# A change to a kernel

A Trainium2 kernel in raw Bass. Each change is traced through the code before it is run; then its result is given, and at the end why.

## The inputs

From the reference program:

~~~python
D_MODEL = 1024
BATCH = 1
SEQ = 128
DEPTH = 1
DEC_BATCH = 1
DEC_SEQ = 512
PAST_LEN = 128
GRID_W = 64
N_FOUR_GROUPS = 4
FOUR_GROUP = 128
FOUR_W = N_FOUR_GROUPS * FOUR_GROUP
N_HEADS = 4
HEAD_K = 128
HEAD_V = 128
HGRN_K_W = N_HEADS * HEAD_K
HGRN_V_W = N_HEADS * HEAD_V
D_FF = 2816
CHUNK = 32
N_MOD = 9
EPS = 1e-6
IN_COLS = FOUR_W + 3 * HGRN_K_W + 2 * HGRN_V_W + 2 * D_MODEL
kernel_name = "hybrid_fnet_hgrn2_macaron_diffusion_step"
_drawn_inputs = setup_inputs
def setup_inputs(seed: int = 0) -> dict:
    key = jax.random.key(seed)
    ks = jax.random.split(key, 17)
    n = jax.random.normal
    f32 = jnp.float32
    return {
        "x_prompt": n(ks[0], (BATCH, SEQ, D_MODEL), f32),
        "x_sample": n(ks[1], (DEC_BATCH, DEC_SEQ, D_MODEL), f32),
        "state_hgrn": 0.5 * n(ks[2], (DEC_BATCH, DEPTH, 2, N_HEADS, HEAD_K, HEAD_V), f32),
        "c": n(ks[3], (DEC_BATCH, D_MODEL), f32),
        "c_ctx": n(ks[4], (D_MODEL,), f32),
        "w_mod": 0.5 * D_MODEL ** -0.5 * n(ks[5], (DEPTH, D_MODEL, N_MOD * D_MODEL), f32),
        "b_mod": 0.01 * n(ks[6], (DEPTH, N_MOD * D_MODEL), f32),
        "norm_pre": 1.0 + 0.05 * n(ks[7], (DEPTH, 3, D_MODEL), f32),
        "norm_post": 1.0 + 0.05 * n(ks[8], (DEPTH, 3, D_MODEL), f32),
        "ffn_w_in": D_MODEL ** -0.5 * n(ks[9], (DEPTH, 2, D_MODEL, 2 * D_FF), f32),
        "ffn_w_out": D_FF ** -0.5 * n(ks[10], (DEPTH, 2, D_FF, D_MODEL), f32),
        "w_in": D_MODEL ** -0.5 * n(ks[11], (DEPTH, D_MODEL, IN_COLS), f32),
        "w_four": FOUR_W ** -0.5 * n(ks[12], (DEPTH, FOUR_W, D_MODEL), f32),
        "hgrn_gain": 1.0 + 0.05 * n(ks[13], (DEPTH, HGRN_V_W), f32),
        "w_hgrn": HGRN_V_W ** -0.5 * n(ks[14], (DEPTH, HGRN_V_W, D_MODEL), f32),
        "w_out": D_MODEL ** -0.5 * n(ks[15], (DEPTH, D_MODEL, D_MODEL), f32),
        "lb_logits": 0.5 * n(ks[16], (DEPTH + 1, 2, HGRN_K_W), f32),
    }
def setup_inputs(seed=0):
    import zlib
    import numpy as np
    out = dict(_drawn_inputs(seed))
    spreads = {}
    factors = {'state_hgrn': 8.0, 'norm_post': 3.451, 'hgrn_gain': 6.248}
    for name, (base, spread) in spreads.items():
        noise = np.random.default_rng([zlib.crc32(name.encode()), seed]).standard_normal(out[name].shape)
        drawn = base * np.exp(spread * noise) if base else spread * noise
        out[name] = __import__('jax').numpy.asarray(drawn.astype(out[name].dtype))
    for name, factor in factors.items():
        out[name] = (out[name] * factor).astype(out[name].dtype)
    return out
~~~

## The kernel

This version passes the check below. Parts that the changes do not touch are left out, as marked.

~~~python
import concourse.bass as bass
from concourse import mybir
P = 128
D = 1024
KT = D // P
CTX, LAT = 128, 512
T = CTX + LAT
HALF = T // 2
QT = T // 4
NCH = T // P
DFF = 2816
FT = DFF // P
# ... lines 13 to 22 left out
ALU = mybir.AluOpType
GROUP = ((0, 1, 2), (3, 4))
G_COLS = ((0, 384), (384, 640))
EARLY_PAIRS = 4
KEEP = [6, 7, 8, 9, 10]
STAGES = [
    ("in0", 2 * FT, [0, 1, 2, 11] + [0, 1, 2] * 14, False),
    ("out0A", FT, [1, 2, 0, 3], False), ("out0B", FT, [0, 4, 5, 1, 2], False),
    ("vuA", 8, [6, 1, 7, 2, 8, 0, 9, 10], False), ("vuB", 8, [6, 1, 7, 2, 8, 0, 9, 10], True),
    ("heads", 4 * NH, [1, 2, 0], False),
    ("merge", 3 * KT, [2, 0, 1], False),
    ("woA", KT, KEEP[:3] + [2, 0, 1] + KEEP[3:], False),
    ("woB", KT, KEEP[:3] + [2, 0, 1] + KEEP[3:], True),
    ("in1A", 2 * EARLY_PAIRS, KEEP[:2] + [2, 0, 1] + KEEP[2:], False),
    ("in1B", 2 * EARLY_PAIRS, KEEP[:2] + [2, 0, 1] + KEEP[2:], True),
    ("in1", 2 * (FT - EARLY_PAIRS), [2, 0, 1], False),
# ... lines 39 to 45 stand in the diff
MERGE += [("br", n) for n in range(EARLY_GATES)]
MERGE += [(kind, n) for n in range(EARLY_GATES, KT) for kind in ("ga", "gb", "br")]
# ... lines 48 to 53 stand in the diff
NLAT = 8 * HB
NF = NLAT + CTX
def plan():
    base, buf, free, order, need, fresh = {}, [], [], [], [], []
    held, landed = {}, {}
    for name, count, ring, again in STAGES:
        base[name] = len(buf)
        for n in range(count):
            i = len(buf)
            s = ring[n % len(ring)]
            buf.append(s)
            if again:
                free.append(None)
                order.append(order[i - count])
                need.append(None)
            else:
# ... lines 70 to 77 left out
    half = FT // 2
# ... lines 79 to 85 left out
    for n, after in ((0, branch), (1, branch), (2, branch), (6, base["woA"] - 1), (7, base["woA"] - 1)):
        free[base["woA"] + n] = after
    for n, after in ((0, base["woA"]), (1, base["woA"] + 1)) + tuple((n, base["in1A"] - 1) for n in (5, 6, 7)):
        free[base["in1A"] + n] = after
    return base, buf, free, order, need, fresh
def hybrid_step_kernel(nc, x_prompt, x_sample, state_hgrn, c, c_ctx, w_mod, b_mod, norm_pre, norm_post,
                       ffn_w_in, ffn_w_out, w_in, w_four, hgrn_gain, w_hgrn, w_out, lb_logits,
                       t_const, t_dft, t_mask, y_prompt, y_sample, new_state):
    BASE, BUF, FREE, ORDER, NEED, FRESH = plan()
# ... lines 95 to 97 left out
    top = [(nc.sbuf_base + 31) // 32 * 32]
    def place(name, shape, dtype, at=None):
        size = mybir.dt.size(dtype)
        for n in shape[1:]:
            size *= n
        if at is None:
            at = top[0]
            top[0] = (at + size + 31) // 32 * 32
        return nc.alloc_sbuf_tensor_at(name, shape, dtype, offset=at)
    XTOK = place("XTOK", [P, NCH, D], fp32)
    h_at = top[0]
    Hhi = place("Hhi", [P, KT, T], fp32r)
    Hlo = place("Hlo", [P, KT, T], fp32r)
    YB = place("YB", [P, KT, T], fp32, at=h_at)
    HL32 = place("HL32", [P, KT, T], fp32, at=h_at + KT * TB)
    mid_at = top[0]
    Mhi = place("Mhi", [P, FT, T], fp32r)
    Mlo = place("Mlo", [P, FT, T], fp32r)
    slab_at = [top[0] + 8192 * s for s in range(3)]
    top[0] += 3 * 8192
    TT = [place(f"TT{s}", [P, T], fp32) for s in (0, 1)]
    tt2_at = top[0]
# ... lines 120 to 125 stand in the diff
    VB = place("VB", [P, 36], fp32)
    MV = place("MV", [P, NMOD * KT, 2], fp32)
    Avec = place("Avec", [P, 3, KT, 2], fp32)
    Gvec = place("Gvec", [P, 3, KT, 2], fp32)
    LB = place("LB", [P, 5, 8], fp32)
# ... lines 131 to 136 stand in the diff
    def slab_buffer(name, at, row=P):
        step = KT * P * 4 if row == P else P * 4
        hi = place(f"{name}_hi", [P, KT, row], fp32r, at=at)
        lo = place(f"{name}_lo", [P, KT, row], fp32r, at=at + step)
        full = place(f"{name}_in", [P, KT, row], fp32, at=at + step)
        return hi[:, :, 0:P], lo[:, :, 0:P], full[:, :, 0:P]
    FIXED = [slab_buffer(f"W{s}", slab_at[s]) for s in range(3)]
    FIXED.append(slab_buffer("W3", h_at + KT * TB, T))
    FIXED += [slab_buffer(f"W{s}", tile_at(n), T) for s, n in ((4, FT + 4), (5, FT + 12))]
    KEPT = {
        "vuA": [slab_buffer(f"V{n}", tile_at(8) + 8192 * n) for n in range(5)],
        "woA": [slab_buffer(f"O{n}", at) for n, at in enumerate(
            (tile_at(20), tile_at(31), tile_at(31) + 8192, tile_at(24), tile_at(24) + 8192))],
        "in1A": [slab_buffer(f"I{n}", at) for n, at in enumerate(
            (tile_at(16), tile_at(38), tile_at(4), tile_at(4) + 8192, tile_at(4) + 2 * 8192))],
    }
    EXTRA = slab_buffer("W11", tile_at(14) - 8192)
    KEPT.update({"vuB": KEPT["vuA"], "woB": KEPT["woA"], "in1B": KEPT["in1A"]})
    W = []
    for name, count, _, _ in STAGES:
        W += [FIXED[s] if s < 6 else EXTRA if s == 11 else KEPT[name][s - 6] for s in BUF[len(W):len(W) + count]]
    JUNK = place("JUNK", [P, WIDE], fp32, at=tt2_at)
    GROW = place("GROW", [48, P], fp32, at=tt2_at)
    DFTS = place("DFTS", [P, 512], fp32, at=tt2_at)
    XH = place("XH", [P, KT, T], fp32, at=tile_at(0))
    rowsA = place("rowsA", [120, P], fp32, at=tile_at(8))
    rowsB = place("rowsB", [36, P], fp32, at=tile_at(8) + 512)
    modrow = [place(f"modrow{r}", [P, 512], fp32, at=tile_at(8) + 1024 + 2048 * r) for r in range(2)]
    late_at = [tile_at(MOD_LATE_FREE), tile_at(FT + MOD_LATE_FREE)]
    early_at = late_at[0] + 16384 + 2048
    modw = [place(f"modw{s}", [P, KT, 512], fp32, at=at)
            for s, at in enumerate((h_at + KT * TB, early_at, early_at + 16384, early_at + 2 * 16384))]
# ... lines 169 to 174 stand in the diff
    KD = place("KD", [P, 2, 2, T], fp32, at=tile_at(12))
    FD = place("FD", [P, 2, 2, T], fp32, at=tile_at(16))
    GT = place("GT", [P, NH, T], fp32, at=tile_at(20))
    AT = place("AT", [P, T], fp32, at=tile_at(24))
    UM = place("UM", [P, 2, WIDE], fp32, at=tile_at(24))
    KX = [place(f"KX{n}", [P, T], fp32, at=tile_at(25 + n)) for n in range(2)]
    OSQ = place("OSQ", [P, T], fp32, at=tile_at(27))
    ATN = place("ATN", [P, NCH, 32], fp32, at=tile_at(27))
    KTOK = place("KTOK", [P, 8, P], fp32, at=tile_at(28))
    SV = place("SV", [P, 2, 4, P], fp32, at=tile_at(28) + 4096)
    SO = place("SO", [P, 2, P], fp32, at=tile_at(28) + 8192)
    vri_at = tile_at(28) + 9216
    VRI = place("VRI", [P, 2, NF], fp32, at=vri_at)
    YF = place("YF", [P, NH, T], fp32, at=vri_at + 2 * TB)
    dft_at = vri_at + 6 * TB
    DFTL = place("DFTL", [P, 8, 512], fp32, at=dft_at)
    SGA = [place(f"SGA{n}", [P, T], fp32, at=tile_at(4 + n)) for n in range(EARLY_GATES)]
    SGB = [place(f"SGB{n}", [P, T], fp32, at=at) for n, at in enumerate((tile_at(7), vri_at, vri_at + TB))]
    Yhi = [place(f"Yhi{g}", [P, T], fp32r, at=dft_at + g * TB) for g in range(NH)]
    Ylo = [place(f"Ylo{g}", [P, T], fp32r, at=at)
           for g, at in enumerate((dft_at + 4 * TB, dft_at + 5 * TB, tile_at(16), tile_at(18)))]
    Ohi = [place(f"Ohi{g}", [P, T], fp32r, at=tile_at(24 + g)) for g in range(NH)]
    Olo = [place(f"Olo{g}", [P, T], fp32r, at=tile_at(n)) for g, n in enumerate((28, 29, 30, 17))]
    MGhi = place("MGhi", [P, KT, T], fp32r, at=tile_at(0))
    MGlo = place("MGlo", [P, KT, T], fp32r, at=tile_at(8))
    g_rows = nc.dram_tensor("g_rows", [48, P], fp32, kind="Internal").ap()
    PP = [nc.alloc_psum_tensor(f"PP{n}", [P, 2, 512], fp32) for n in range(4)]
    def bank(n):
        return PP[n // 2][:, n % 2, :]
    def quads(ap):
        return ap.rearrange("p (a b) -> p a b", b=P)
    def halves(n):
        return PP[n][:, :, 0:HALF]
    def flat(n):
        return PP[n][:, :, :].rearrange("p a b -> p (a b)")
    def near(n):
        return PP[n][:, 0, 0:NCH * 32].rearrange("p (a b) -> p a b", b=32)
    def far(n):
        return PP[n][:, 0, 0:NCH * 64].rearrange("p (a b) -> p a b", b=64)
# ... lines 214 to 218 left out
    def sem(name):
        if name not in sems:
            sems[name] = nc.alloc_semaphore(name)
        return sems[name]
# ... lines 223 to 229 left out
    def out_slabs(b):
        return KT // 2 if b == 1 else FT // 2
# ... lines 232 to 239 left out
    def y_need(b, t, blk):
        grp = int(t > 2)
        if t in (2, 4):
            return slab_done, BASE[out_stage(b, grp)] + (blk + 1) * out_slabs(b)
        return sem("y_done"), b * 6 + ((2 * blk + t) if t < 3 else 4 + blk) + 1
    def t_banks(b):
        return (2, 3) if b == 1 else (6, 7)
    def cond(t):
        return int(t > 0)
    def gains_of(t):
        return HL32[:, :, 3 * P:4 * P] if t == 0 else HL32[:, :, 4 * P:5 * P]
    def level_ap(tensor, hd, first, tokens, h):
        base = tensor[:, 0, hd % 2, first:first + tokens]
        return bass.AP(base.tensor, base.offset,
                       [[4 * T, P], [2 * h, tokens // (2 * h)], [2 * T + h, 2], [1, h]])
    def early_bank(grp, j, u):
# ... lines 256 to 261 stand in the diff
    block = block_cm.__enter__()
    @block.sync
    def _(sp):
        sp.dma_start(ident[:, :], t_const).then_inc(sem("const_in"), 16)
        sp.dma_start(rowsA[0:72, :], b_mod.rearrange("l (r q) -> (l r) q", q=P)).then_inc(sem("rows_in"), 16)
        sp.dma_start(rowsA[72:96, :], norm_pre.rearrange("l s (r q) -> (l s r) q", q=P)).then_inc(sem("rows_in"), 16)
        sp.dma_start(rowsA[96:120, :], norm_post.rearrange("l s (r q) -> (l s r) q", q=P)).then_inc(sem("rows_in"), 16)
        sp.dma_start(rowsB[0:4, :], hgrn_gain.rearrange("l (r q) -> (l r) q", q=P)).then_inc(sem("rows_in"), 16)
        sp.dma_start(rowsB[4:20, :], lb_logits.rearrange("l d (r q) -> (l d r) q", q=P)).then_inc(sem("rows_in"), 16)
        sp.dma_start(rowsB[20:28, :], c.rearrange("l (r q) -> (l r) q", q=P)).then_inc(sem("rows_in"), 16)
        sp.dma_start(rowsB[28:36, :], c_ctx.rearrange("(r q) -> r q", q=P)).then_inc(sem("rows_in"), 16)
        sp.dma_start(XTOK[:, 0, :], x_prompt[0]).then_inc(sem("x_in0"), 16)
        for t in range(1, NCH):
            sp.dma_start(XTOK[:, t, :], x_sample[0, (t - 1) * P:t * P, :]).then_inc(sem(f"x_in{t}"), 16)
        wm = w_mod[0].rearrange("(k p) n -> p k n", p=P)
        def load_early_mod(i):
            n = MOD_ROUNDS[i // 2][i % 2]
            sp.dma_start(modw[i][:, :, :], wm[:, :, n * 512:(n + 1) * 512]).then_inc(sem(f"modw_in{i}"), 16)
        def load(i, k0, kn, src):
            if FREE[i] >= 0:
                sp.wait_ge(slab_done, FREE[i] + 1)
            sp.dma_start(W[i][2][:, k0:k0 + kn, :], src).then_inc(raw_full[BUF[i]], 16)
        def load_wide(i, w, k, first_col):
            if FREE[i] >= 0:
                sp.wait_ge(slab_done, FREE[i] + 1)
            s = BUF[i]
            for kk in range(2):
                sp.dma_start(W[i][2][:, 4 * kk:4 * kk + 4, :],
                             w[:, k + kk, first_col:first_col + WIDE].rearrange("p (b c) -> p b c", c=P))\
                    .then_inc(raw_full[s], 16)
        def load_mod(i):
            s = i % 2
            sp.dma_start(modl[s][:, :, :], wm[:, :, (MOD_EARLY + i) * 512:(MOD_EARLY + i + 1) * 512])\
                .then_inc(sem(f"modl_in{s}"), 16)
# ... lines 296 to 298 left out
        def load_gains(b):
            sp.wait_ge(sem("g_out"), 16)
            sp.wait_ge(slab_done, BASE[OUT_A[b]])
            for cnd in range(2):
                src = bass.AP(g_rows.tensor, g_rows.offset + (16 * b + cnd) * P, [[0, P], [2 * P, KT], [1, P]])
                sp.dma_start(gains_of(cnd), src).then_inc(sem("g_in"), 16)
            if b == 0:
                sp.dma_start(YB[:, 0:7, tile_cols(4)], t_mask).then_inc(sem("mask_in"), 16)
# ... lines 307 to 311 left out
                    load_gains(b)
                load_wide(i + m, w, 2 * (m % n), m // n * WIDE)
        w0 = ffn_w_in[0, 0].rearrange("(k p) n -> p k n", p=P)
        def load_in0(n):
            first_col = n // 2 * P + n % 2 * DFF
            load(n, 0, KT, w0[:, :, first_col:first_col + P])
        load_early_mod(0)
        load_early_mod(1)
        for n in range(3):
            load_in0(n)
        load_early_mod(2)
        load_early_mod(3)
        load_in0(3)
        load_mod(0)
        sp.wait_ge(sem("mod_mm"), MOD_EARLY)
        load_mod(1)
# ... lines 328 to 335 stand in the diff
        load_out(0, 0, wo0)
        load_out(0, 1, wo0)
        wi = w_in[0].rearrange("(k p) n -> p k n", p=P)
        for m in range(8):
            load_wide(BASE["vuA"] + m, wi, 2 * (m % 4), (W_IN_V, 0)[m // 4])
        sp.wait_ge(sem("y_ss"), y_seq(0, 4, 1) + 1)
        sp.dma_start(DFTS[:, :], t_dft[:, 0:512]).then_inc(sem("dft_in"), 16)
        sp.dma_start(DFTL[:, :, :], t_dft[:, 512:512 + 8 * 512].rearrange("p (a b) -> p a b", b=512))\
            .then_inc(sem("dft_in"), 16)
        for hd in range(NH):
            for m, first_col in enumerate((W_IN_Q, W_IN_ZF, W_IN_ZB, W_IN_G)):
                at = first_col + hd * P
                load(BASE["heads"] + 4 * hd + m, 0, KT, wi[:, :, at:at + P])
        w4 = w_four[0].rearrange("(k p) n -> p k n", p=P)
        wh = w_hgrn[0].rearrange("(k p) n -> p k n", p=P)
        for m, (kind, n) in enumerate(MERGE):
# ... lines 352 to 364 left out
        for j in range(EARLY_PAIRS, FT):
# ... lines 366 to 369 left out
        for t in range(NCH - 1):
            sp.wait_ge(sem("x_new"), 2 * NCH + t + 1)
            dst = y_prompt[0] if t == 0 else y_sample[0, (t - 1) * P:t * P, :]
            sp.dma_start(dst, XTOK[:, t, :]).then_inc(sem("y_out"), 16)
        for half in range(2):
            cols = slice(half * WIDE, half * WIDE + WIDE)
            sp.wait_ge(sem("x_last"), half + 1)
            sp.dma_start(y_sample[0, 3 * P:4 * P, cols], XTOK[:, 4, cols]).then_inc(sem("y_out"), 16)
        sp.wait_ge(sem("y_out"), 16 * (NCH + 1))
    @block.gpsimd
    def _(pool):
# ... lines 381 to 389 left out
        for n, i in enumerate(FRESH):
# ... lines 391 to 398 left out
    def _(pe):
        mm = nc.tensor.matmul
        def passes(i, hi, lo):
            return enumerate(((W[i][0], hi), (W[i][0], lo), (W[i][1], hi)))
# ... lines 403 to 408 left out
        def slab(i, outs, x, spans, k_of=range(KT), lead=True, tail=True):
            for n, k in enumerate(k_of):
                hi, lo = x[n]
                for a, (w, src) in passes(i, hi, lo):
                    for out, (c0, c1) in zip(outs, spans):
                        m = mm(out[:, 0:c1 - c0], w[:, k, :], src[:, c0:c1],
# ... lines 415 to 417 left out
        def both(n):
            return PP[n][:, 0, :], PP[n][:, 1, :]
        h_tiles = [(Hhi[:, k, :], Hlo[:, k, :]) for k in range(KT)]
        def wide(i, hi, lo, k, tiles, bank_of, lead, tail, done=None, used_up=True):
            slab_ready(i)
            for t in tiles:
                out = quads(bank(bank_of(t)))
                for kk in range(2):
                    wh, wl = (w[:, 4 * kk:4 * kk + 4, :] for w in W[i][0:2])
                    xh, xl = hi[:, k + kk, tile_cols(t)], lo[:, k + kk, tile_cols(t)]
                    mm(out, xh, wh, start=lead and kk == 0, stop=False)
                    mm(out, xh, wl, start=False, stop=False)
                    m = mm(out, xl, wh, start=False, stop=tail and kk == 1)
# ... lines 431 to 433 left out
                m.then_inc(slab_done, 1)
        def stat(src, pr, one):
            for q in range(4):
                m = mm(PP[pr][32 * q:32 * q + 32, 0, 0:QT], one[:, 0:32], src[:, q * QT:(q + 1) * QT],
                       start=True, stop=True)
            return m
        def spread(pr):
            for q in range(4):
                at = q % 2 * QT
                m = mm(PP[pr][:, q // 2, at:at + QT], SEL[:, q, :], RQ[:, :], start=True, stop=True)
            return m
        def transpose(out, in_):
            k = in_.shape[0]
            return nc.tensor.transpose(out, in_, ident[0:k, 0:k])
        pe.wait_ge(sem("const_in"), 16)
# ... lines 449 to 455 stand in the diff
                m = mm(PP[3][32 * q:32 * q + 32, 0, :], S2[:, k, 30 - 2 * i:62 - 2 * i], w[:, k, :],
                       start=first and k < 4, stop=k >= 4, skip_group_check=not first)
            m.then_inc(sem("mod_mm"), 1)
        def early_mod(i):
            pe.wait_ge(sem(f"modw_in{i}"), 16)
            pe.wait_ge(sem("silu_c"), 2)
            if i == 2:
                pe.wait_ge(sem("modrow"), 1)
            mod_slab(modw[i], i % 2, i % 2 == 0)
        def fold_mod(i, rows):
            pe.wait_ge(sem("modrow"), i + 1)
            for q in range(4):
                at = i * P + q * 32
                m = mm(PP[3][:, 1, at:at + 32], rows[:, q * P:(q + 1) * P], ident[:, P:P + 32],
                       start=True, stop=True)
# ... lines 471 to 545 left out
        def out_banks_free(b, grp, blk):
            if b != 1:
                if grp == 0 and blk == 1:
                    pe.wait_ge(sem("gate_ready"), FT if b == 0 else 2 * FT + EARLY_PAIRS)
                elif grp == 1 and blk == 0:
                    pe.wait_ge(sem("hid_ready"), FT if b == 0 else 2 * FT + EARLY_PAIRS)
# ... lines 552 to 568 left out
            if n:
                pe.wait_ge(sem("gate_ready"), n)
            slab(i, g_outs, h_tiles, spans).then_inc(slab_done, 1)
            slab_ready(i + 1)
            if n:
                pe.wait_ge(sem("hid_ready"), n)
            slab(i + 1, u_outs, h_tiles, spans).then_inc(slab_done, 1)
        def first_slab(n, ks):
            pe.wait_ge(sem("first_lo"), FIRST_LO.index((n, ks[-1] // 4)) + 1)
            for k in ks:
                pe.wait_ge(sem("h0_ready"), k + 1)
                hi, lo = h_tiles[k]
                for a, (w, src) in passes(n, hi, lo):
                    for half in range(2):
                        m = mm(PP[n][:, half, 0:HALF], w[:, k, :], src[:, half * HALF:(half + 1) * HALF],
                               start=k == 0 and a == 0, stop=k == KT - 1 and a == 2)
# ... lines 585 to 596 stand in the diff
        early_mod(2)
        early_mod(3)
        first_slab(2, (0,))
        fold_mod(1, modrow[1])
        first_slab(2, (1, 2, 3))
        for n in range(3):
            first_slab(n, range(KT // 2, KT))
        for j in range(1, FT):
            if j == 1:
                slab_ready(3)
                pe.wait_ge(sem("hid_ready"), 1)
                slab(3, both(1), h_tiles, SPAN2).then_inc(slab_done, 1)
                late_mods(3)
            else:
                slab_ready(2 * j)
                pe.wait_ge(sem("gate_ready"), j)
# ... lines 613 to 618 left out
            if j == MOD_LATE:
                fold_mod(2, modrowl)
            if j == MOD_LATE + 2:
                pe.wait_ge(sem("mod_set"), 2)
                transpose(PP[2][0:48, 0, 0:P], Gvec[:, :, :, :].rearrange("p a b c -> p (a b c)"))\
# ... lines 624 to 626 left out
        for grp, stage in enumerate(("vuA", "vuB")):
# ... lines 628 to 649 left out
        def diagonal(hd):
# ... lines 651 to 655 left out
            for ch in range(NCH):
                for q in range(4):
                    at = ch * P + 32 * q
                    m = mm(near(pair_of(hd, 0))[32 * q:32 * q + 32, ch, :], KX[0][:, at:at + 32],
                           QD[:, 0, hd % 2, at:at + 32], start=True, stop=True)
            m.then_inc(sem("lev_mm"), 1)
        def level(hd, lev):
# ... lines 663 to 673 left out
            for ch in range(NCH):
                if lev == 7:
                    for q in range(2):
                        at, other = ch * P + 64 * q, ch * P + 64 * (1 - q)
                        m = mm(far(pair_of(hd, lev))[64 * q:64 * q + 64, ch, :], KX[lev % 2][:, at:at + 64],
                               QD[:, 1 - q, hd % 2, other:other + 64], start=True, stop=True)
                    continue
                for q in range(4):
# ... lines 682 to 684 left out
                    m = mm(near(pair_of(hd, lev))[32 * q:32 * q + 32, ch, :], KX[lev % 2][:, at:at + 32],
                           queries, start=True, stop=True)
            m.then_inc(sem("lev_mm"), 1)
        def keys_to_tokens(hd):
            pe.wait_ge(sem("k_done"), 7 * hd + 7)
            pe.wait_ge(sem("at_done"), 7 * hd + 6)
            for e, (d, ch) in enumerate(KEYS):
                m = transpose(flat(pair_of(hd, 0))[:, e * P:(e + 1) * P], KD[:, d, hd % 2, tile_cols(ch)])
            m.then_inc(sem("kT"), 1)
        def key_values(hd):
            pe.wait_ge(sem("ktok"), hd + 1)
            pe.wait_ge(sem("at_done"), 7 * hd + 7)
            for e, (d, ch) in enumerate(KEYS):
                m = mm(flat(pair_of(hd, 1))[:, e * P:(e + 1) * P], KTOK[:, e, :], VT[:, ch, tile_cols(hd)],
                       start=True, stop=True)
            m.then_inc(sem("kv_mm"), 1)
        def outputs(hd):
            pe.wait_ge(sem("sv_done"), hd + 1)
            for ch in range(NCH):
                out = flat(pair_of(hd, 0))[:, tile_cols(ch)]
                m = mm(out, VT[:, ch, tile_cols(hd)], AT[:, tile_cols(ch)], start=True, stop=ch == 0)
                if ch:
                    mm(out, SV[:, 0, ch - 1, :], QD[:, 1, hd % 2, tile_cols(ch)], start=False, stop=False)
                    m = mm(out, SV[:, 1, 4 - ch, :], QD[:, 0, hd % 2, tile_cols(ch)], start=False, stop=True)
# ... lines 709 to 716 left out
        def positions(g, part):
# ... lines 718 to 721 left out
            out = PP[1][:, part, :]
            mm(out[:, NLAT:NF], UT[:, 0, tile_cols(g)], DFTS[:, 256 + part * P:256 + (part + 1) * P],
# ... lines 724 to 727 left out
            mm(grid[:, 0::4, :], UT[:, 1, tile_cols(g)], rows(0, 0, 4), start=True, stop=True)
            mm(grid[:, 2::4, :], UT[:, 2, tile_cols(g)], rows(0, 2, 4), start=True, stop=True)
            mm(grid[:, 1::2, :], UT[:, 3, tile_cols(g)], rows(0, 1, 2), start=True, stop=False)
            m = mm(grid[:, 1::2, :], UT[:, 4, tile_cols(g)], rows(1, 1, 2), start=False, stop=True)
            if part:
                m.then_inc(sem("v_ready"), 1)
        def channels(g):
            pe.wait_ge(sem("v_re"), g + 1)
            pe.wait_ge(sem("v_im"), g + 1)
            for part in range(2):
                m = mm(PP[1][:, part, 0:NF], DFTS[:, part * P:(part + 1) * P], VRI[:, part, :], start=True, stop=True)
# ... lines 739 to 803 left out
        for m, (kind, n) in enumerate(MERGE):
# ... lines 805 to 825 left out
        for j in range(EARLY_PAIRS):
# ... lines 827 to 829 left out
            for u in range(2):
# ... lines 831 to 835 left out
                elif j > 1:
                    pe.wait_ge(sem("hid_ready" if u else "gate_ready"), FT + j - 1)
# ... lines 838 to 841 left out
        for j in range(EARLY_PAIRS):
            for u in range(2):
                i = BASE["in1B"] + 2 * j + u
                slab_ready(i)
                if j > 1:
                    pe.wait_ge(sem("hid_ready" if u else "gate_ready"), FT + EARLY_PAIRS + j - 1)
                slab(i, (bank(early_bank(1, j, u)),), h_tiles, (G_COLS[1],)).then_inc(slab_done, 1)
        for j in range(EARLY_PAIRS, FT):
            ffn_pair(BASE["in1"] + 2 * (j - EARLY_PAIRS), FT + EARLY_PAIRS + j, both(0), both(1), SPAN2)
        out_group(2, 0, Mhi, Mlo, ("mid_lo", FT + EARLY_PAIRS))
# ... lines 852 to 854 left out
    def _(act):
# ... lines 856 to 862 left out
        def after_slab(i, lag=1):
            act.wait_ge(slab_done, i + 1)
            for _ in range(2):
                if prepared[0] < len(FRESH) and FREE[FRESH[prepared[0]]] <= i - lag:
# ... lines 867 to 872 left out
        A(VA[:, :], PP[2][:, 0, 0:120], ACT.Copy).then_inc(sem("vec_evac"), 1)
        A(VB[:, :], PP[2][:, 1, 0:36], ACT.Copy).then_inc(sem("vec_evac"), 1)
        act.wait_ge(sem("vec_evac"), 2)
        A(S2[:, :, 30], VB[:, 28:36], ACT.Silu).then_inc(sem("silu_c"), 1)
        A(S2[:, :, 31], VB[:, 20:28], ACT.Silu).then_inc(sem("silu_c"), 1)
# ... lines 878 to 890 left out
        def mod_rows(slabs, rows):
            act.wait_ge(sem("mod_mm"), slabs)
            A(rows[:, :], PP[3][:, 0, :], ACT.Copy).then_inc(sem("modrow"), 1)
# ... lines 894 to 898 left out
        mod_rows(2, modrow[0])
# ... lines 900 to 904 left out
        mod_rows(MOD_EARLY, modrow[1])
# ... lines 906 to 932 left out
        def h_high_half(b, t):
            act.wait_ge(sem("x_T"), b * NCH + t + 1)
            cnd = cond(t)
            for k in range(KT // 2, KT):
                m = A(HL32[:, k, tile_cols(t)], bank(t_banks(b)[1])[:, k % 4 * P:(k % 4 + 1) * P], ACT.Identity,
                      bias=MV[:, 3 * (b + 1) * KT + k, cnd:cnd + 1], scale=Avec[:, b + 1, k, cnd:cnd + 1])
# ... lines 939 to 1008 left out
                if m == 0:
                    y_std(b, 3)
                    y_std(b, 4)
                x_square(b, 3 + m)
                x_hat(b, 3 + m)
            elif m in (4, 6):
                h_high_half(b, {4: 3, 6: 4}[m])
                h_hi(b, {4: 3, 6: 4}[m])
        def gate_out(n, outs):
            if n:
                act.wait_ge(sem("hid_ready"), n)
            A(outs[0], outs[1], ACT.Silu).then_inc(sem("gate_ready"), 1)
        def hidden_hi(n, j, c0, c1):
            act.wait_ge(sem("hid_ready"), n + 1)
            A(Mhi[:, j, c0:c1], TT[1][:, c0:c1], ACT.Copy).then_inc(sem("mid_hi"), 1)
# ... lines 1024 to 1033 stand in the diff
                act.wait_ge(sem("g_rows"), 1)
                act.dma_start(g_rows, GROW[:, :]).then_inc(sem("g_out"), 16)
        act.wait_ge(sem("g_out"), 16)
        out_group(0, 0)
        out_group(0, 1)
        for grp, stage in enumerate(("vuA", "vuB")):
            for m in range(8):
                after_slab(BASE[stage] + m)
                if grp == 0:
                    second_steps(0, m)
                if m % 4 == 3:
                    blk = m // 4
                    at = (0, 3)[blk] if grp == 0 else (0, 2)[blk] - 3
                    for t in GROUP[grp]:
                        A((VT, UT)[blk][:, t, :], bank(at + t), ACT.Copy).then_inc(sem("vu_out"), 1)
        heads = BASE["heads"]
# ... lines 1050 to 1074 left out
        def token_keys(hd):
            act.wait_ge(sem("kT"), hd + 1)
            for b in range(2):
                m = A(KTOK[:, 4 * b:4 * b + 4, :], quads(PP[pair_of(hd, 0)][:, b, :]), ACT.Copy)
            m.then_inc(sem("ktok"), 1)
        def context_states(hd):
# ... lines 1081 to 1084 left out
            A(SO[:, :, :], PP[pr][:, :, 0:P], ACT.Copy).then_inc(sem("so_ready"), 1)
# ... lines 1086 to 1093 left out
        def output_std(hd):
            act.wait_ge(sem("o_stat"), hd + 1)
            A(RQ[:, :], PP[pair_of(hd, 1)][:, 0, 0:QT], ACT.Sqrt, bias=EPS, scale=float(D // P))\
                .then_inc(sem("o_std"), 1)
        def positions_re(g):
# ... lines 1099 to 1101 left out
            A(VRI[:, 0, :], PP[1][:, 0, 0:NF], ACT.Copy).then_inc(sem("v_re"), 1)
        def channels_im(g):
            act.wait_ge(sem("yf_ready"), g + 1)
            A(VRI[:, 0, :], PP[1][:, 1, 0:NF], ACT.Copy).then_inc(sem("im_moved"), 1)
# ... lines 1106 to 1147 left out
        for m, (n, pr) in enumerate(((0, 0), (0, 1), (1, 0))):
# ... lines 1149 to 1163 left out
        for m, (kind, n) in enumerate(MERGE):
# ... lines 1165 to 1172 left out
        for stage, grp in (("in1A", 0), ("in1B", 1)):
            c0, c1 = G_COLS[grp]
            for j in range(EARLY_PAIRS):
                n = FT + grp * EARLY_PAIRS + j
# ... lines 1177 to 1181 left out
                    h_high_half(1, 4)
                    h_hi(1, 4)
        for j in range(EARLY_PAIRS, FT):
            i = BASE["in1"] + 2 * (j - EARLY_PAIRS)
            after_slab(i)
            gate_out(FT + EARLY_PAIRS + j, (two(TT[0][:, :]), halves(0)))
            after_slab(i + 1)
            hidden_hi(FT + EARLY_PAIRS + j, j, 0, T)
        out_group(2, 0)
        out_group(2, 1)
    @block.vector
    def _(dve):
        V = nc.vector
        chain = [0]
        def link(ins):
            chain[0] += 1
# ... lines 1198 to 1208 stand in the diff
        V.tensor_tensor(LB[:, 2, :], VB[:, 12:20], LB[:, 0, :], ALU.subtract).then_inc(sem("lb_max"), 1)
        dve.wait_ge(sem("lb_exp"), 1)
        link(V.tensor_tensor(LB[:, 0, :], LB[:, 1, :], LB[:, 2, :], ALU.add))
        link(V.reciprocal(LB[:, 2, :], LB[:, 0, :]))
        link(V.tensor_tensor(LB[:, 3, :], LB[:, 1, :], LB[:, 2, :], ALU.mult))
        link(V.tensor_scalar(LB[:, 4, :], LB[:, 3, :], -1.0, 1.0, ALU.mult, ALU.add))
        dve.wait_ge(sem("x0_sd"), 1)
        V.reciprocal(ST[:, 7, :], ST[:, 6, :]).then_inc(sem("x0_r"), 1)
        for t in range(NCH):
            dve.wait_ge(sem("x0_T"), t + 1)
            V.tensor_copy(XH[:, :, tile_cols(t)], quads(flat(t % 3))).then_inc(sem("x0_feat"), 1)
        def mod_vectors(block_at, slabs):
            t0, step = 4 * slabs[0], 4 * (slabs[1] - slabs[0])
            span = slice(t0, 4 * slabs[-1] + 4)
            def groups(ap):
                return bass.AP(ap.tensor, ap.offset, [ap.ap[0], [step * ap.ap[1][0], len(slabs)], [ap.ap[1][0], 4]])
            for cnd in range(2):
                sums = PP[3][:, 1, block_at:block_at + P].rearrange("p (q i c) -> p i q c", q=4, c=2)
                link(V.tensor_tensor(groups(MV[:, span, cnd]), sums[:, 0:len(slabs), :, cnd], groups(VA[:, span]),
                                     ALU.add))
        def gains(b, pre_part, post_part, k0=0, k1=KT):
            for cnd in range(2):
                sc = MV[:, (3 * b + 1) * KT + k0:(3 * b + 1) * KT + k1, cnd]
                gt = MV[:, (3 * b + 2) * KT:(3 * b + 3) * KT, cnd]
                pre = VA[:, 72 + b * KT + k0:72 + b * KT + k1]
                post = VA[:, 96 + b * KT:96 + (b + 1) * KT]
                if pre_part:
                    link(V.scalar_tensor_tensor(Avec[:, b, k0:k1, cnd], sc, 1.0, pre, ALU.add, ALU.mult))
                if post_part:
                    link(V.scalar_tensor_tensor(Gvec[:, b, :, cnd], gt, 1.0 if b == 1 else 0.5, post,
                                                ALU.mult, ALU.mult))
        def first_affine(k):
            for cnd, t0, t1 in ((0, 0, CTX), (1, CTX, T)):
                m = V.tensor_scalar(HL32[:, k, t0:t1], XH[:, k, t0:t1], Avec[:, 0, k, cnd:cnd + 1],
                                    MV[:, k, cnd:cnd + 1], ALU.mult, ALU.add)
# ... lines 1244 to 1257 left out
        def y_gain(b, t, blk):
            dve.wait_ge(sem("g_in"), 32 * (b + 1))
            dve.wait_ge(sem("y_ss"), y_seq(b, t, blk) + 1)
            V.tensor_tensor(YB[:, 4 * blk:4 * blk + 4, tile_cols(t)], quads(bank(y_bank(b, t, blk))),
                            gains_of(t)[:, 4 * blk:4 * blk + 4, :], ALU.mult).then_inc(sem("y_g"), 1)
        def y_sum(b, t):
            dve.wait_ge(sem("y_ss"), y_seq(b, t, 1) + 1)
            V.tensor_tensor(ST[:, 2, t:t + 1], ST[:, 0, t:t + 1], ST[:, 1, t:t + 1], ALU.add)\
                .then_inc(sem("y_sum"), 1)
        def x_add(b, t):
            dve.wait_ge(sem("y_sd"), b * NCH + t + 1)
            link(V.reciprocal(ST[:, 4, t:t + 1], ST[:, 3, t:t + 1]))
            dve.wait_ge(sem("y_g"), y_seq(b, t, 1) + 1)
            V.scalar_tensor_tensor(quads(XTOK[:, t, :]), YB[:, :, tile_cols(t)], ST[:, 4, t:t + 1],
                                   quads(XTOK[:, t, :]), ALU.mult, ALU.add).then_inc(sem("x_new"), 1)
        def x_add_last():
            dve.wait_ge(sem("y_sd"), 3 * NCH)
            link(V.reciprocal(ST[:, 4, 4:5], ST[:, 3, 4:5]))
            dve.wait_ge(sem("y_g"), y_seq(2, 4, 1) + 1)
            for half in range(2):
                ks, cols = slice(4 * half, 4 * half + 4), slice(half * WIDE, half * WIDE + WIDE)
                V.scalar_tensor_tensor(quads(XTOK[:, 4, cols]), YB[:, ks, tile_cols(4)], ST[:, 4, 4:5],
                                       quads(XTOK[:, 4, cols]), ALU.mult, ALU.add).then_inc(sem("x_last"), 1)
# ... lines 1281 to 1283 left out
        def h_affine(b, t):
            dve.wait_ge(sem("x_T"), b * NCH + t + 1)
            cnd = cond(t)
            for k in range(KT // 2):
                m = V.tensor_scalar(HL32[:, k, tile_cols(t)], bank(t_banks(b)[0])[:, k * P:(k + 1) * P],
                                    Avec[:, b + 1, k, cnd:cnd + 1], MV[:, 3 * (b + 1) * KT + k, cnd:cnd + 1],
                                    ALU.mult, ALU.add)
# ... lines 1291 to 1346 left out
            else:
                y_gain(2, 3, 1)
                y_sum(2, 3)
                x_add(2, 3)
                y_sum(2, 4)
                y_gain(2, 4, 1)
                x_add_last()
        def hidden(n, j, c0, c1, u):
            dve.wait_ge(sem("gate_ready"), n + 1)
            if n:
                dve.wait_ge(sem("mid_hi"), n)
                dve.wait_ge(sem("mid_lo"), n)
            if c1 - c0 == T:
                V.tensor_tensor(two(TT[1][:, :]), two(TT[0][:, :]), u, ALU.mult).then_inc(sem("hid_ready"), 1)
            else:
                V.tensor_tensor(TT[1][:, c0:c1], TT[0][:, c0:c1], u, ALU.mult).then_inc(sem("hid_ready"), 1)
# ... lines 1363 to 1373 stand in the diff
                gains(2, True, True)
                V.memset(LB[:, 0, 0:1], 0.0).then_inc(sem("mod_set"), 2)
        dve.wait_ge(sem("mask_in"), 16)
        for q in range(4):
            part = slice(32 * q, 32 * q + 32)
            m = V.tensor_copy(near_mask[part, :, :], YB[part, 0:NEAR, 4 * P + 32 * q:4 * P + 32 * q + 32])
        link(m)
        first_group(0)
        x_scale(0, 3)
        x_scale(0, 4)
        h_affine(0, 3)
        h_low(0, 3)
        h_affine(0, 4)
        h_low(0, 4)
        def mix_tiles():
            dve.wait_ge(sem("vu_out"), 10)
            for a in range(2):
                V.tensor_tensor(UM[:, a, :], UT[:, 1 + a, :], UT[:, 3 + a, :], ALU.add)
                m = V.tensor_tensor(UT[:, 3 + a, :], UT[:, 1 + a, :], UT[:, 3 + a, :], ALU.subtract)
            link(m)
            V.tensor_tensor(UT[:, 1, :], UM[:, 0, :], UM[:, 1, :], ALU.add)
# ... lines 1395 to 1401 left out
        def gated(h, m, dst):
# ... lines 1403 to 1405 left out
            V.tensor_tensor(two(dst), two(TT[0][:, :]), halves(0), ALU.mult).then_inc(sem("tt0_free"), 1)
        def gate_and_keys(h, d):
            dve.wait_ge(sem("t_ready"), 4 * h + d + 2)
            at = d * NH + h
            link(V.tensor_scalar(FD[:, 1 - d, h % 2, :], TT[1 - d][:, :], LB[:, 4, at:at + 1], LB[:, 3, at:at + 1],
                                 ALU.mult, ALU.add))
            V.tensor_scalar(KD[:, d, h % 2, :], FD[:, 1 - d, h % 2, :], -1.0, 1.0, ALU.mult, ALU.add)\
                .then_inc(sem("tt0_free" if d else "tt1_free"), 1)
        def scale_keys(hd, lev):
# ... lines 1415 to 1418 left out
            V.tensor_tensor(blocks(KD, hd, 0, h, 0), blocks(KD, hd, 0, h, 0), totals(hd, 1, h, 1), ALU.mult)
            V.tensor_tensor(blocks(KD, hd, 1, h, 1), blocks(KD, hd, 1, h, 1), totals(hd, 0, h, 0), ALU.mult)\
                .then_inc(sem("k_done"), 1)
        def scale_queries(hd, lev):
# ... lines 1423 to 1425 left out
            V.tensor_tensor(blocks(QD, hd, 0, h, 0), blocks(QD, hd, 0, h, 0), totals(hd, 0, h, 1), ALU.mult)
            V.tensor_tensor(blocks(QD, hd, 1, h, 1), blocks(QD, hd, 1, h, 1), totals(hd, 1, h, 0), ALU.mult)\
# ... lines 1428 to 1430 left out
            V.tensor_tensor(tot[:, :, :, 0], tot[:, :, :, 0], tot[:, :, :, h], ALU.mult).then_inc(sem("f_done"), 1)
# ... lines 1432 to 1450 left out
        def first_queries(hd):
            dve.wait_ge(sem("lev_mm"), 8 * hd + 1)
            V.tensor_tensor(QD[:, 0, hd % 2, :], QD[:, 0, hd % 2, :], FD[:, 0, hd % 2, :], ALU.mult)\
                .then_inc(sem("q_done"), 1)
        def carry_states(hd):
# ... lines 1456 to 1459 left out
            for e in range(3):
                V.scalar_tensor_tensor(SV[:, 0, e + 1, :], SV[:, 0, e, :],
                                       FD[:, 1, hd % 2, (e + 1) * P:(e + 1) * P + 1],
                                       kv[:, (e + 1) * P:(e + 2) * P], ALU.mult, ALU.add)
                m = V.scalar_tensor_tensor(SV[:, 1, e + 1, :], SV[:, 1, e, :],
                                           FD[:, 0, hd % 2, (4 - e) * P:(4 - e) * P + 1],
                                           kv[:, (7 - e) * P:(8 - e) * P], ALU.mult, ALU.add)
                if e < 2:
                    link(m)
                else:
                    m.then_inc(sem("sv_done"), 1)
        def output_gated(hd):
            dve.wait_ge(sem("o_sq"), hd + 1)
            V.scalar_tensor_tensor(GT[:, hd, :], flat(pair_of(hd, 0))[:, 0:T], VB[:, hd:hd + 1], GT[:, hd, :],
                                   ALU.mult, ALU.mult).then_inc(sem("o_gated"), 1)
            dve.wait_ge(sem("o_std"), hd + 1)
            V.reciprocal(RQ[:, :], RQ[:, :]).then_inc(sem("o_rstd"), 1)
        def output_norm(hd):
            dve.wait_ge(sem("o_spread"), hd + 1)
            dve.wait_ge(sem("o_gated"), hd + 1)
            V.tensor_tensor(two(GT[:, hd, :]), two(GT[:, hd, :]), halves(pair_of(hd, 0)), ALU.mult)\
                .then_inc(sem("o_full"), 1)
        def positions_im(g):
# ... lines 1483 to 1485 left out
            V.tensor_copy(VRI[:, 1, :], PP[1][:, 1, 0:NF]).then_inc(sem("v_im"), 1)
        def fourier_out(g):
            dve.wait_ge(sem("im_moved"), g + 1)
            re, im = PP[1][:, 0, :], VRI[:, 0, :]
            grid = [x[:, 0:NLAT].rearrange("p (a b) -> p a b", b=HB) for x in (re, im)]
            out = YF[:, g, CTX:T].rearrange("p (a b) -> p a b", b=64)
            V.tensor_tensor(YF[:, g, 0:CTX], re[:, NLAT:NF], im[:, NLAT:NF], ALU.add)
            V.tensor_tensor(out[:, :, 0:HB], grid[0], grid[1], ALU.add)
            row = out[:, 0, 63:64]
            V.tensor_tensor(bass.AP(row.tensor, row.offset, [row.ap[0], [-1, 31]]),
# ... lines 1496 to 1499 left out
        for h in range(NH):
# ... lines 1501 to 1515 left out
            V.tensor_tensor(QD[:, 1, h % 2, :], QD[:, 0, h % 2, :], FD[:, 1, h % 2, :], ALU.mult)
# ... lines 1517 to 1524 left out
            V.tensor_tensor(KX[0][:, :], KD[:, 0, h % 2, :], KD[:, 1, h % 2, :], ALU.add).then_inc(sem("ks_ready"), 1)
# ... lines 1526 to 1557 left out
        for m, (kind, n) in enumerate(MERGE):
# ... lines 1559 to 1563 left out
            V.tensor_tensor(two(a[:, :]), two(a[:, :]), halves(branch_banks(n)[0]), ALU.mult)\
                .then_inc(sem("branch_a"), 1)
            V.tensor_tensor(two(b[:, :]), two(b[:, :]), halves(branch_banks(n)[1]), ALU.mult)\
# ... lines 1567 to 1571 left out
            V.tensor_tensor(TT[2][:, :], a[:, :], b[:, :], ALU.add).then_inc(sem("mg_ready"), 1)
# ... lines 1573 to 1593 left out
        def early_hidden(grp, j):
            c0, c1 = G_COLS[grp]
            dve.wait_ge(slab_done, BASE[("in1A", "in1B")[grp]] + 2 * j + 2)
            hidden(FT + grp * EARLY_PAIRS + j, j, c0, c1, bank(early_bank(grp, j, 1))[:, 0:c1 - c0])
# ... lines 1598 to 1605 left out
        for j in range(EARLY_PAIRS, FT):
            dve.wait_ge(slab_done, BASE["in1"] + 2 * (j - EARLY_PAIRS) + 2)
            hidden(FT + EARLY_PAIRS + j, j, 0, T, halves(1))
# ... lines 1609 to 1613 left out
def _tables():
# ... lines 1615 to 1621 left out
    row, col = t // 64, t % 64
    turn_lat = 2 * np.pi * ((8 * (row[:, None] * row[None, :] % 8) + col[:, None] * col[None, :] % 64) % 64) / 64
# ... lines 1624 to 1628 left out
def kernel(**inputs):
# ... lines 1630 to 1635 left out
    feed = [(name, _np.ascontiguousarray(inputs[name])) for name in _INS] + list(_tables().items())
# ... lines 1637 to 1639 left out
    for i, shape in enumerate(_OUTS):
# ... lines 1641 to 1644 left out
~~~

## The check

Each version is built for the chip and then run in the instruction-level simulator with its race detector on. The run must end, and the outputs must be finite and agree with the reference within bounds. A version can fail by a data race, a semaphore race, a deadlock, NaN or inf, wrong values, a read of memory that it has not written, or a refusal by the build. The simulator fills memory that was never written with NaN and refuses most reads of bytes that still belong to an earlier tile.

## Change 1, to the kernel above

~~~diff
--- before.py
+++ after.py
@@ -39,7 +39,7 @@
     ("out1A", FT, [2, 0, 1, 3], False), ("out1B", FT, [1, 4, 5, 2, 0], False),
 ]
 MOD_ROUNDS = ((0, 2), (1, 3))
-MOD_AFTER = [3, 5, 6] + list(range(7, 28, 2))
+MOD_AFTER = [3, 4]
 EARLY_GATES = 3
 LAST = 3
 MERGE = [(kind, n) for n in range(EARLY_GATES) for kind in ("ga", "gb")]
@@ -48,6 +48,7 @@
 MOD_EARLY = 4
 MOD_LATE = NMOD * D // 512 - MOD_EARLY
 MOD_LATE_FREE = MOD_LATE
+MOD_PE = len(MOD_AFTER)
 KEYS = [(0, 0), (0, 1), (0, 2), (0, 3), (1, 0), (1, 2), (1, 3), (1, 4)]
 HB = 33
 NEAR = 5
@@ -120,6 +121,7 @@
     TT.append(place("TT2", [P, T], fp32))
     ident = place("ident", [P, P + 32], fp32)
     ones_d = place("ones_d", [P, 32], fp32)
+    sel_at = top[0]
     SEL = place("SEL", [P, 4, P], fp32)
     RQ = place("RQ", [P, QT], fp32)
     VA = place("VA", [P, 120], fp32)
@@ -131,6 +133,7 @@
     ST = place("ST", [P, 8, NCH], fp32)
     spare = place("spare", [P, 4], fp32)
     near_mask = place("near_mask", [P, NEAR, 32], u8)
+    ONE = place("ONE", [P, 62], fp32)
     assert top[0] <= nc.sbuf_usable_end, (top[0], nc.sbuf_usable_end)
     def tile_at(n):
         return mid_at + n * TB
@@ -169,6 +172,9 @@
     modl = [place(f"modl{s}", [P, KT, 512], fp32, at=late_at[s]) for s in (0, 1)]
     modrowl = place("modrowl", [P, 512], fp32, at=late_at[0] + 16384)
     S2 = place("S2", [P, KT, 62], fp32, at=late_at[1] + 16384)
+    MSUM = [[place(f"MSUM{a}{cnd}", [P, 512], fp32, at=at) for cnd, at in enumerate(ats)] for a, ats in enumerate((
+        (late_at[0] + 16384 + 2048, late_at[1] + 16384 + 2048), (tt2_at, sel_at),
+        (tile_at(12), tile_at(12) + 2048), (tile_at(FT + 12), tile_at(FT + 12) + 2048)))]
     VT = place("VT", [P, NCH, WIDE], fp32, at=tile_at(0))
     UT = place("UT", [P, NCH, WIDE], fp32, at=tile_at(4))
     QD = place("QD", [P, 2, 2, T], fp32, at=tile_at(8))
@@ -256,6 +262,10 @@
         return ((4, 0), (6, 2))[grp][j % 2] + u
     def branch_banks(n):
         return (0, 1) if n == 1 else (2, 3)
+    def mod_set(i):
+        return MSUM[(2, 0)[(i - MOD_PE) // 2 % 2] + i % 2]
+    def mod_added(i):
+        return MOD_EARLY + (i + 1 if i < MOD_PE else MOD_PE + (i - MOD_PE) // 2 + 1)
     def pair_of(hd, lev):
         return 2 + (hd + lev) % 2
     block_cm = nc.Block()
@@ -328,8 +338,11 @@
         late = 2
         for n in range(4, 2 * FT):
             load_in0(n)
-            while late < MOD_LATE and FREE[n] >= MOD_AFTER[late - 2]:
-                sp.wait_ge(sem("mod_mm"), MOD_EARLY + late - 1)
+            while late < MOD_LATE and FREE[n] >= (MOD_AFTER[late - 2] if late < 2 + MOD_PE else 2 * late - 3):
+                if late < 2 + MOD_PE:
+                    sp.wait_ge(sem("mod_mm"), mod_added(late - 2))
+                else:
+                    sp.wait_ge(sem("mod_sum"), late - 1 - MOD_PE)
                 load_mod(late)
                 late += 1
         wo0 = ffn_w_out[0, 0].rearrange("(k p) n -> p k n", p=P)
@@ -449,7 +462,7 @@
         pe.wait_ge(sem("rows_in"), 16 * 7)
         transpose(PP[2][:, 0, 0:120], rowsA[:, :]).then_inc(sem("vec_T"), 1)
         transpose(PP[2][:, 1, 0:36], rowsB[:, :]).then_inc(sem("vec_T"), 1)
-        pe.wait_ge(sem("ones_set"), 2)
+        pe.wait_ge(sem("ones_set"), 1)
         def mod_slab(w, i, first=False):
             for k in range(KT):
                 q = k % 4
@@ -585,12 +598,20 @@
             if ks[-1] == KT - 1:
                 m.then_inc(slab_done, 1)
         def late_mods(n):
-            for i in range(MOD_LATE):
+            for i in range(MOD_PE):
                 if MOD_AFTER[i] == n:
                     pe.wait_ge(sem(f"modl_in{i % 2}"), 16 * (i // 2 + 1))
                     if i == 0:
                         pe.wait_ge(sem("modrow"), 2)
                     mod_slab(modl[i % 2], i, i == 0)
+            for i in range(MOD_PE, MOD_LATE, 2):
+                if n == 2 * (i + 2):
+                    pe.wait_ge(sem("mod_sum"), i + 2 - MOD_PE)
+                    for q in range(4):
+                        row = 2 * (i + q // 2) + q % 2
+                        m = mm(PP[3][32 * q:32 * q + 32, 0, :], ONE[:, 30 - row:62 - row],
+                               mod_set(i + q // 2)[q % 2][:, :], start=False, stop=True, skip_group_check=True)
+                    m.then_inc(sem("mod_mm"), 1)
         for k in range(KT // 2):
             first_slab(0, (k,))
             first_slab(1, (k,))
@@ -1024,10 +1045,10 @@
         for j in range(FT):
             after_slab(2 * j)
             gate_out(j, (two(TT[0][:, :]), halves(2 if j == 1 else 0)))
+            if j == MOD_LATE:
+                mod_rows(mod_added(MOD_LATE - 1), modrowl)
             after_slab(2 * j + 1)
             hidden_hi(j, j, 0, T)
-            if j == MOD_LATE - 1:
-                mod_rows(MOD_EARLY + MOD_LATE, modrowl)
             if j == MOD_LATE + 2:
                 act.wait_ge(sem("g_T"), 1)
                 A(GROW[:, :], PP[2][0:48, 0, 0:P], ACT.Copy).then_inc(sem("g_rows"), 1)
@@ -1198,11 +1219,9 @@
             ins.then_inc(sem("dve_chain"), 1)
             dve.wait_ge(sem("dve_chain"), chain[0])
         V.memset(S2[:, :, :], 0.0).then_inc(sem("s2_zero"), 1)
+        link(V.memset(ONE[:, :], 0.0))
+        V.memset(ONE[:, 30:31], 1.0)
         V.memset(ones_d[:, :], 1.0 / D).then_inc(sem("ones_set"), 1)
-        link(V.memset(SEL[:, :, :], 0.0))
-        for q in range(4):
-            m = V.memset(SEL[32 * q:32 * q + 32, q, :], 1.0 / 32)
-        m.then_inc(sem("ones_set"), 1)
         dve.wait_ge(sem("vec_evac"), 2)
         link(V.tensor_tensor(LB[:, 0, :], VB[:, 4:12], VB[:, 12:20], ALU.max))
         link(V.tensor_tensor(LB[:, 1, :], VB[:, 4:12], LB[:, 0, :], ALU.subtract))
@@ -1363,11 +1382,34 @@
             dve.wait_ge(sem("mid_hi"), n + 1)
             V.tensor_tensor(Mlo[:, j, c0:c1], TT[1][:, c0:c1], Mhi[:, j, c0:c1].bitcast(fp32), ALU.subtract)\
                 .then_inc(sem("mid_lo"), 1)
+        summed = [0]
+        def mod_sum(i):
+            dve.wait_ge(sem(f"modl_in{i % 2}"), 16 * (i // 2 + 1))
+            if i >= MOD_PE + 4:
+                dve.wait_ge(sem("mod_mm"), mod_added(i - 4))
+            for k in range(KT):
+                for cnd in range(2):
+                    w, weight, acc = modl[i % 2][:, k, :], S2[:, k, 30 + cnd:31 + cnd], PP[2][:, cnd, :]
+                    if k == 0:
+                        m = V.tensor_scalar(acc, w, weight, S2[:, 0, 0:1], ALU.mult, ALU.add)
+                    else:
+                        dve.wait_ge(sem("mod_part"), summed[0] - 1)
+                        m = V.scalar_tensor_tensor(acc if k < KT - 1 else mod_set(i)[cnd][:, :], w, weight, acc,
+                                                   ALU.mult, ALU.add)
+                    if (k, cnd) != (KT - 1, 1):
+                        m.then_inc(sem("mod_part"), 1)
+                        summed[0] += 1
+            m.then_inc(sem("mod_sum"), 1)
         for j in range(FT):
             dve.wait_ge(slab_done, 2 * j + 2)
             hidden(j, j, 0, T, halves(1))
+            if MOD_PE <= j + 1 < MOD_LATE:
+                mod_sum(j + 1)
             if j == MOD_LATE:
                 dve.wait_ge(sem("mod_fold"), 3)
+                link(V.memset(SEL[:, :, :], 0.0))
+                for q in range(4):
+                    V.memset(SEL[32 * q:32 * q + 32, q, :], 1.0 / 32)
                 mod_vectors(2 * P, range(MOD_EARLY, MOD_EARLY + MOD_LATE))
                 gains(0, False, True)
                 gains(1, True, True)
~~~

### Trace

1. Hunks in order.
 - `MOD_AFTER` becomes `[3, 4]` and `MOD_PE` = 2. The old list had 14 entries, so `MOD_LATE` = 14.
 - `sel_at` names SEL's address. `ONE` [P,62] is a new 256-byte allocation.
 - `MSUM` is four pairs of [P,512] aliases. `mod_set` and `mod_added` are index helpers.
 - SP: late loads are gated by `mod_mm` or by the new `mod_sum`.
 - PE: `ones_set` wait 2→1. `late_mods` runs two full slabs, then six pair sums into PP[3] bank 6.
 - ACT: `mod_rows(..., modrowl)` moves from the end of j=13 to mid j=14.
 - DVE: ONE is set at the start and SEL at j=14. `mod_sum` uses PP[2] (banks 4, 5), `mod_part` and `mod_sum`.

2. Space, in bytes: XTOK 20480, H 40960, M 112640, slabs 24576, three TT 7680, ident 640, ones_d 128, SEL 2048, RQ 640, VA 480, VB 160, MV 576 (NMOD 9), Avec and Gvec 384, LB 160, ST 160, spare 32, near_mask 160, ONE 256. The sum is 212160. The Trainium skill's SBUF page gives about 208 KiB usable, 212992, so 832 remain for `nc.sbuf_base`, which is not printed. It fits unless that base takes more of the usable space than remains; a small risk stays open.

3. Where do the MSUM aliases land, in tiles of 2560 bytes from `mid_at`? `late_at` is tiles 14 and 36. The modl buffers cover 14–20.4 and 36–42.4, modrowl 20.4–21.2, S2 (1984 bytes) starts at 42.4. MSUM[0] is 21.2–22.0 and 43.2–44.0, MSUM[2] 12–13.6, MSUM[3] 34–35.6. MSUM[1] is 2048 bytes of TT2 and exactly SEL's 2048. None overlaps modl, modrowl or S2.

4. MSUM[2] overlaps W11 (tiles 10.8–14), which holds slab 3. Its first write is `mod_sum(2)` in DVE trip j=1, behind `dve.wait_ge(slab_done, 2 * j + 2)` = 4, so slab 3 is consumed. modw1 and modw3 lie under MSUM[0] and MSUM[3]; PE ran `early_mod(3)` before slab 3, and MATMULs complete in order, so that same wait covers them.

5. Does Mhi[12] overwrite MSUM[2] too early? i=10, 11 use sets 2 and 3 and are read at n=24. ACT writes Mhi[12] after `hid_ready` 13, and `hidden(12)` needs slab_done 26, slab 25. With `late_mods(24)` after slab 24, those matmuls precede slab 25. The call site is in the left-out lines 613–618; the old list's entries 6 and 7 show that both parities are served. Mlo[12] and Mlo[13] follow the same wait on DVE.

6. The last sets, i=12 and 13, are MSUM[0] and MSUM[1], read at n=28. Mhi[21] and Mlo[21] come at j=21. GROW (over `tt2_at`) is written at j=16 after `g_T`. SEL is set after `mod_fold` 3, whose fold follows those matmuls. All later.

7. Set reuse: `mod_sum(6)` waits `mod_added(2)` = 4+2+0+1 = 7, the pair (2,3). `mod_sum(8)` waits 8, the pair (4,5). `mod_sum(13)` waits `mod_added(9)` = 10, the pair (8,9). Each set is freed by exactly the pair that used it.

8. SP loads. For n≥7, `FREE[n]` = n−3. At n=7 (FREE 4), `load_mod(2)` waits mod_mm 5 and `load_mod(3)` waits 6. At n=8, `load_mod(4)` waits `mod_sum` 1, the reads of `mod_sum(2)` on modl0. At n=26, `load_mod(13)` waits 10, which is `mod_sum(11)`. Each `modl_in` semaphore has one DMA in flight, and `mod_sum(i)` waits for 16*(i//2+1): i=2 gives 32, i=13 gives 112.

9. Deadlock? `mod_sum(2)` at DVE j=1 needs `load_mod(2)`, which follows load 7, which needs slab_done 5. Slab 4 needs gate_ready 2, already given; late_mods(3) needs modl0's first load and modrow 2. DVE issued `hidden(1)` before blocking, so PE proceeds. In the middle, `mod_sum(8)` at j=7 needs load 16, hence slab_done 14, while `hidden(7)` already saw 16. The last, `mod_sum(13)` at j=12, needs load 26, slab_done 24, with 26 seen. PE at n=2(i+2) waits `mod_sum` ≥ i: for i=12 it waits 12, produced at j=12, while PE is at j=14. No cycle.

10. ACT at j=14: after `gate_out(14)` it waits mod_mm `mod_added(13)` = 4+2+5+1 = 12. PE gives 4+2+6 = 12, the last after slab 28. It then raises modrow to 3; the PE fold at j=MOD_LATE waits for it, and DVE waits mod_fold 3 after `hidden(14)`. If the fold stands after slab 29, hid_ready 14 suffices. Closed.

11. PP[2] users: `first_slab(2)` writes it and ACT reads `halves(2)` for j=1. `hidden(1)` waits gate_ready 2, so the first `V.tensor_scalar(acc, ...)` follows that read. From j=2 PE uses `both(0)` and `both(1)` as far as printed, and `PP[2][0:48, 0, 0:P]` is written at j=16 behind `mod_set`. No bank is shared at one time.

12. Chain inside `mod_sum`: (0,0) and (0,1) give mod_part 1 and 2. (1,0) waits summed−1 = 1, (1,1) waits 2. (7,0) waits 13, which is (6,0), and (7,1) waits 14, which is (6,1). The total is 15 per call; the second call's (1,0) waits 16, its own (0,0). The vector page warns that DRAIN does not protect a same-engine read-after-write; these waits do.

13. Operands: w is SBUF, acc is the only PSUM tensor input, outputs are fp32, and the scalars are fp32 [P,1]. `S2[:, 0, 0:1]` is column 0, still zero, since ACT writes only 30 and 31. The silu writes reach DVE through PE's `silu_c` wait and slab_done.

14. Values: DVE sums over k per partition, and `ONE[:, 30-row:62-row]` puts its 1 at output row `row`. For i=12, q=3: row 27, slice 3:35, inside 62. The old layout put slab i's conditions in rows 2i and 2i+1, summed over four quadrants by the fold. Now one quadrant holds the row and the others gain zeros. Late slab 0 opened all four quadrants over 512 columns with start, so `has_written` is set and start=False adds, by the PSUM page's rule.

15. ONE is linked zero, then column 30, then `ones_d` raises `ones_set` to 1, which PE awaits. No printed line waits for 2. SEL's last four memsets carry no increment, but linked operations and `mod_set` follow on strict-FIFO DVE, and PE waits `mod_set` 2 at j=16. Printed SEL readers are in `spread`, for the later RQ values; an earlier call is not shown.

16. Weighing: the riskiest new access is the MSUM[2] write and read near Mhi[12], closed by `hidden`'s slab_done order. What stays open is the 832-byte margin, the call site of `late_mods` and any unseen `ones_set` wait. No printed line yields a fault, so a pass is expected.

Verdict before the run: it passes the check (chance of passing: 84 in 100).

### Result

The version passed the check.

## Why change 1 passed

A near version failed with a data race:

~~~text
RaceCondition: Single-core race (core 0)
READ(PP2) without proper synchronization with prior op WRITE(PP2) which is DVE instruction #67, but this READ is only synchronized with DVE instructions through #66.
[cut]
~~~

From that version to this one:

~~~diff
--- before.py
+++ after.py
@@ -1397,5 +1397,5 @@
                         m = V.scalar_tensor_tensor(acc if k < KT - 1 else mod_set(i)[cnd][:, :], w, weight, acc,
                                                    ALU.mult, ALU.add)
-                    if k < KT - 1:
+                    if (k, cnd) != (KT - 1, 1):
                         m.then_inc(sem("mod_part"), 1)
                         summed[0] += 1
~~~

The easiest place to break is the accumulation in `mod_sum`. For each condition, `acc` in `PP[2]` is written by one vector operation and read two operations later. Every operation with `k > 0` waits through `dve.wait_ge(sem("mod_part"), summed[0] - 1)`.

That wait is right only if every operation but the last is counted, which is what `if (k, cnd) != (KT - 1, 1):` does. From a call's starting count s, (6,0) raises s+13, (6,1) raises s+14 and (7,0) raises s+15. So (7,1) waits for s+14, the write it reads.

The near version counted only under `if k < KT - 1:`. There (7,0) raised nothing, `summed[0]` stayed at s+14, and (7,1) waited for s+13, which is (6,0). Its read of `PP2` was left unordered with (6,1). The message fits: the write is DVE #67 and the read is synchronized only through #66. That #67 is (6,1) is likely, since the ids are not mapped to code.

The deciding rule is in the code and the message: the producer must be covered before the read, by a wait that reaches, directly or through another engine's wait, its own increment or that of a later vector operation, or by an explicit drain. The vector page agrees that the pipeline DRAIN does not make a same-engine read-after-write safe. It also reports that one intervening operation removed the staleness it measured, and (7,0) intervenes here, so harm from the near version on a chip is not run.

The trace in hindsight. The forecast was right. Step 12 decided it: it counted 15 increments per call and had (7,1) wait for 14, (6,1), the pair at stake in the near version. The sums recount: 212160 bytes, `mod_added(13)` = 12, `load_mod(13)` waiting for 10, row 27 giving slice 3:35. Step 3 did not weigh `JUNK`, which also lies at `tt2_at` under `MSUM[1]`; its uses are left out. Steps 2, 5, 10, 11 and 15 leaned on unprinted parts: the SBUF base, the `late_mods` call, the fold's place, and other users of `PP[2]` and `SEL`. The pass settles these for the build and the simulator.

To carry over. When a same-engine PSUM accumulation alternates between two accumulators and waits on a running count minus one, count the increments through the last trip and check that the final operation's wait reaches its own producer.
